# A change to a kernel

A Trainium2 kernel in Tile. Each change is traced through the code before it is run; then its result is given, and at the end why.

## The inputs

From the reference program:

~~~python
D_MODEL = 1024
BATCH = 1
SEQ = 1024
DEPTH = 2
PLE_DIM = 256
N_EVEN = (DEPTH + 1) // 2
N_ODD = DEPTH // 2
S5_WIDTH = D_MODEL // 2
S5_GROUP = 16
S5_GROUPS = S5_WIDTH // S5_GROUP
S5_STATE = 64
SB_HEAD_DIM = 64
SB_HEADS = (D_MODEL // 2) // SB_HEAD_DIM
SB_WIDTH = SB_HEADS * SB_HEAD_DIM
MIX_WIDTH = S5_WIDTH + SB_WIDTH
IN_WIDTH = S5_WIDTH + 3 * SB_WIDTH
Q_BLOCK = 128
POOL_WINDOWS = (2, 4, 8, 16)
POOL_GROUP = D_MODEL // len(POOL_WINDOWS)
D_FF = 4 * D_MODEL
EPS = 1e-6
DT_MIN = 1e-3
DT_MAX = 1e-1
kernel_name = "hybrid_s5_stickbreak_pool_trunk"
_first_inputs = setup_inputs
_narrow_inputs = setup_inputs
~~~

The reference program's inputs, by name, type and shape:

~~~text
x: float32 [1, 1024, 1024]
p: float32 [2, 1, 1024, 256]
ln_mix_even: float32 [1, 1024]
w_in_even: float32 [1, 1024, 2048]
s5_lambda_re: float32 [1, 32, 64]
s5_lambda_im: float32 [1, 32, 64]
s5_log_dt: float32 [1, 32]
s5_b_re: float32 [1, 32, 64, 16]
s5_b_im: float32 [1, 32, 64, 16]
s5_c_re: float32 [1, 32, 16, 64]
s5_c_im: float32 [1, 32, 16, 64]
s5_d: float32 [1, 512]
s5_w_glu: float32 [1, 512, 512]
sb_q_gain: float32 [1, 64]
sb_k_gain: float32 [1, 64]
w_out_even: float32 [1, 1024, 1024]
ln_mix_odd: float32 [1, 1024]
pool_w: float32 [1, 4, 256, 256]
pool_scale: float32 [1, 1024]
ln_mlp: float32 [2, 1024]
w_mlp_up: float32 [2, 1024, 4096]
w_mlp_down: float32 [2, 4096, 1024]
ln_ple: float32 [2, 1024]
w_ple_gate: float32 [2, 1024, 1024]
w_ple_up: float32 [2, 256, 1024]
~~~

## The kernel

This version passes the check below. Parts that the changes do not touch are left out, as marked.

~~~python
import math
from contextlib import ExitStack
import numpy as np
import concourse.bass as bass
import concourse.tile as tile
from concourse import mybir
from concourse.masks import make_identity
F32 = mybir.dt.float32
F32R = mybir.dt.float32r
BF16 = mybir.dt.bfloat16
I32 = mybir.dt.int32
AF = mybir.ActivationFunctionType
ALU = mybir.AluOpType
PSUM = bass.MemoryType.PSUM
P = 128
SEQ = 1024
HT = 512
# ... lines 18 to 25 left out
CST, CST_N = {}, 0
for _n, _w in (("ident", 128), ("sel", 32), ("selT", 128), ("mask", 128), ("corr", 64)):
# ... lines 28 to 30 left out
G_EVEN, G_ODD, G_POOL, G_MLP, G_PLE = 0, 8, 16, (24, 32), (40, 48)
class Kern:
    def __init__(self, ctx, tc, A):
# ... lines 34 to 40 stand in the diff
        if bufs is None:
            bufs = self.bufs.get(tag, 1)
# ... lines 43 to 48 stand in the diff
    def const(self, shape, name, dt=F32):
        return self.sb.tile(shape, dt, tag="c_" + name, name=name, bufs=1)
    def consts(self):
        nc, A, v = self.nc, self.A, self.nc.vector
# ... lines 53 to 55 left out
        self.ident, self.sel, self.selT = cut["ident"], cut["sel"], cut["selT"]
# ... lines 57 to 63 left out
        v.tensor_copy(out=self.identb, in_=cut["ident"])
        v.tensor_copy(out=self.maskb, in_=cut["mask"])
        self.qg = self.const([P, 2], "qg")
# ... lines 67 to 73 stand in the diff
        ap = b[0][0:shape[0], b[1]:b[1] + n]
        b[1] += n
        if dt != F32:
            ap = ap.bitcast(dt)
        if len(shape) > 2:
            names = "abcd"[:len(shape) - 1]
            ap = ap.rearrange(f"p ({' '.join(names)}) -> p {' '.join(names)}", **dict(zip(names, shape[1:])))
# ... lines 81 to 85 left out
    def exp_small(self, x, out):
# ... lines 87 to 91 left out
        v.tensor_scalar(out=k, in0=r, scalar1=1.0 / math.log(2.0), scalar2=MAGIC, op0=ALU.mult, op1=ALU.add)
        v.tensor_single_scalar(out=k, in_=k, scalar=-MAGIC, op=ALU.add)
        v.scalar_tensor_tensor(out=r, in0=k, scalar=-LN2_HI, in1=r, op0=ALU.mult, op1=ALU.add)
        v.scalar_tensor_tensor(out=r, in0=k, scalar=-LN2_LO, in1=r, op0=ALU.mult, op1=ALU.add)
        v.tensor_single_scalar(out=q, in_=r, scalar=1.0 / 5040, op=ALU.mult)
        for c in (720, 120, 24, 6, 2, 1):
            v.scalar_tensor_tensor(out=q, in0=q, scalar=1.0 / c, in1=r, op0=ALU.add, op1=ALU.mult)
        v.scalar_tensor_tensor(out=q, in0=q, scalar=1.0, in1=m, op0=ALU.add, op1=ALU.mult)
        v.tensor_single_scalar(out=k, in_=k, scalar=127.0, op=ALU.add)
# ... lines 101 to 103 left out
    def sincos_small(self, x, s, c):
        v = self.nc.vector
        k, r, r2, ps, pc, m, m1 = (self.s5_small(f"sc{i}") for i in range(7))
        ki = self.s5_small("sci").bitcast(I32)
        kj = self.s5_small("scj").bitcast(I32)
        v.tensor_scalar(out=k, in0=x, scalar1=2.0 / math.pi, scalar2=MAGIC, op0=ALU.mult, op1=ALU.add)
        v.tensor_single_scalar(out=k, in_=k, scalar=-MAGIC, op=ALU.add)
        for i, p in enumerate((PIO2_1, PIO2_2, PIO2_3)):
            v.scalar_tensor_tensor(out=r, in0=k, scalar=-p, in1=x if i == 0 else r, op0=ALU.mult, op1=ALU.add)
        v.tensor_tensor(out=r2, in0=r, in1=r, op=ALU.mult)
        v.tensor_single_scalar(out=ps, in_=r2, scalar=1.0 / 362880, op=ALU.mult)
        for a in (-1.0 / 5040, 1.0 / 120, -1.0 / 6):
            v.scalar_tensor_tensor(out=ps, in0=ps, scalar=a, in1=r2, op0=ALU.add, op1=ALU.mult)
        v.scalar_tensor_tensor(out=ps, in0=ps, scalar=1.0, in1=r, op0=ALU.add, op1=ALU.mult)
        v.tensor_single_scalar(out=pc, in_=r2, scalar=-1.0 / 3628800, op=ALU.mult)
        for a in (1.0 / 40320, -1.0 / 720, 1.0 / 24, -0.5):
            v.scalar_tensor_tensor(out=pc, in0=pc, scalar=a, in1=r2, op0=ALU.add, op1=ALU.mult)
        v.tensor_single_scalar(out=pc, in_=pc, scalar=1.0, op=ALU.add)
# ... lines 122 to 124 left out
        v.tensor_scalar(out=m1, in0=m, scalar1=-1.0, scalar2=1.0, op0=ALU.mult, op1=ALU.add)
# ... lines 126 to 137 left out
    def s5_params(self):
        nc, A = self.nc, self.A
# ... lines 140 to 152 left out
        S = self.s5_small
# ... lines 154 to 159 left out
        AR2 = self.s5t([P, 16, 2, 9])
        AI2 = self.s5t([P, 16, 2, 9])
# ... lines 162 to 179 left out
        v.tensor_tensor(out=fi, in0=t0, in1=t1, op=ALU.subtract)
# ... lines 181 to 183 left out
        for n in (1, 2, 4):
            br_ = AR[:, :, n:n + 1].to_broadcast([P, 16, n])
            bi_ = AI[:, :, n:n + 1].to_broadcast([P, 16, n])
            xr, xi = AR[:, :, 1:n + 1], AI[:, :, 1:n + 1]
            yr, yi = AR[:, :, n + 1:2 * n + 1], AI[:, :, n + 1:2 * n + 1]
            tt = tp[:, :, 0:n]
            mu(yr, xr, br_)
            mu(tt, xi, bi_)
            v.tensor_tensor(out=yr, in0=yr, in1=tt, op=ALU.subtract)
            mu(yi, xr, bi_)
            mu(tt, xi, br_)
            v.tensor_tensor(out=yi, in0=yi, in1=tt, op=ALU.add)
        g.tensor_copy(out=AR2[:, :, 1, :], in_=AR)
        g.tensor_copy(out=AI2[:, :, 1, :], in_=AI)
        self.mag8 = S("mag8")
# ... lines 199 to 203 left out
        for lv in range(9):
            yr, yi = S(f"rr{lv}"), S(f"ri{lv}")
            mu(yr, xr, xr)
            mu(t0, xi, xi)
            v.tensor_tensor(out=yr, in0=yr, in1=t0, op=ALU.subtract)
            v.scalar_tensor_tensor(out=yi, in0=xr, scalar=2.0, in1=xi, op0=ALU.mult, op1=ALU.mult)
            if lv >= 2:
                mu(t0, yr, yr)
                mu(t1, yi, yi)
                v.tensor_tensor(out=t0, in0=t0, in1=t1, op=ALU.add)
                v.tensor_scalar(out=t0, in0=t0, scalar1=-0.5, scalar2=1.5, op0=ALU.mult, op1=ALU.add)
                mu(yr, yr, t0)
                mu(yi, yi, t0)
                self.rot.append((yr, yi))
            xr, xi = yr, yi
        B2 = self.s5t([P, 16, 2, 16])
        tb = self.t([P, 16, 16], "t2", name="tb")
        fr_ = fr.unsqueeze(2).to_broadcast([P, 16, 16])
        fi_ = fi.unsqueeze(2).to_broadcast([P, 16, 16])
        mu(B2[:, :, 0, :], bre, fr_)
        mu(tb, bim, fi_)
        v.tensor_tensor(out=B2[:, :, 0, :], in0=B2[:, :, 0, :], in1=tb, op=ALU.subtract)
        mu(B2[:, :, 1, :], bim, fr_)
        mu(tb, bre, fi_)
        v.tensor_tensor(out=B2[:, :, 1, :], in0=B2[:, :, 1, :], in1=tb, op=ALU.add)
        self.AR2, self.AI2, self.B2 = AR2, AI2, B2
        self.turned = [self.s5t([P, 4, 2, 16]) for _ in range(3)]
        self.cmask = self.s5t([P, P])
        g.memset(self.cmask, 1.0)
# ... lines 233 to 239 stand in the diff
        ms = slice(4 * gt, 4 * gt + 4)
        for lv in range(7):
            n = 1 << lv
            er, ei = (x[:, ms].unsqueeze(2).to_broadcast([P, 4, n]) for x in self.rot[lv])
            xr, xi = co[:, :, 0:n], si[:, :, 0:n]
            yr, yi = co[:, :, n:2 * n], si[:, :, n:2 * n]
            tt = self.t([P, 2, 4, 64], "t2", name="tt")
            ta, tb = tt[:, 0, :, 0:n], tt[:, 1, :, 0:n]
            g.tensor_tensor(out=yr, in0=xr, in1=er, op=ALU.mult)
            g.tensor_tensor(out=ta, in0=xi, in1=ei, op=ALU.mult)
            g.tensor_tensor(out=yi, in0=xr, in1=ei, op=ALU.mult)
            g.tensor_tensor(out=tb, in0=xi, in1=er, op=ALU.mult)
# ... lines 252 to 261 stand in the diff
        neg = lambda o, i: g.tensor_single_scalar(out=o, in_=i, scalar=-1.0, op=ALU.mult)
        g.tensor_copy(out=BS[:, :, 1, :], in_=B2[:, :, 0, :])
        neg(BS[:, :, 0, :], B2[:, :, 1, :])
        g.tensor_copy(out=C2[:, :, 0, :], in_=cre)
# ... lines 266 to 285 stand in the diff
                    nc.tensor.matmul(pk[0:16, m], self.B2[rows, 4 * gt + m, ri, :],
                                     ca[rows, 2 * m + ri].rearrange("p j h -> p (j h)"),
                                     start=(ri == 0), stop=(ri == 1))
            nc.scalar.copy(out=kt[:, g2::2], in_=pk[0:16])
        k0 = kt[:, :, 0:16]
        dI = self.t([16, 8, 16], "t2", name="dI")
# ... lines 292 to 343 stand in the diff
        S = []
        for ri in range(2):
            a, b = t("ra"), t("rb")
            tt(v, a, V[ri], co, ALU.mult)
            tt(v, b, V[1 - ri], si, ALU.mult)
            tt(v, a, a, b, ALU.add if ri == 0 else ALU.subtract)
# ... lines 350 to 366 stand in the diff
                nc.tensor.matmul(py[:, m], U[:, gl], M[:, gl], start=True, stop=False)
                for ri in range(2):
                    nc.tensor.matmul(py[:, m], X[rows, ri, m, :],
                                     ca[rows, 2 * m + ri].rearrange("p j h -> p (j h)"),
# ... lines 371 to 381 stand in the diff
            nc.scalar.copy(out=hi, in_=src)
        else:
# ... lines 384 to 393 stand in the diff
        raw = self.t([P, 1024], tags[0], name="wr")
        hi, lo = (self.t([P, 1024], tags[1], F32R, name="w") for _ in range(2))
        self.nc.sync.dma_start(out=raw, in_=src)
        self.split(raw, hi, lo, hi_eng, self.wlo)
        return tuple(t.rearrange("p (k n) -> p k n", k=K) for t in (hi, lo))
    def gemm(self, ps, w, m, x):
        K = len(x)
        cs = slice(m * P, (m + 1) * P)
        for k in range(K):
            (wh, wl), (xh, xl) = (w[0][:, k, cs], w[1][:, k, cs]), x[k]
            for i, (a, b) in enumerate(((wh, xh), (wl, xh), (wh, xl))):
                self.nc.tensor.matmul(ps, a, b, start=(k == 0 and i == 0), stop=(k == K - 1 and i == 2))
    def gemm_wide(self, ps, w, x):
        for k in range(8):
            xh, xl = x[k]
            for i in range(3):
                for p, (wh, wl) in zip(ps, w):
                    a, b = ((wh, xh), (wl, xh), (wh, xl))[i]
                    self.nc.tensor.matmul(p, a[:, k], b, start=(k == 0 and i == 0), stop=(k == 7 and i == 2))
    def norm_add(self, hf, x, add_eng):
        nc = self.nc
        if self.acc[hf] is None:
            self.acc[hf] = self.t([P, HT], "t2", name="acc")
            nc.scalar.activation(out=self.acc[hf], in_=x, func=AF.Square)
        else:
            sq = self.t([P, HT], "t2", name="sq")
            nc.scalar.activation(out=sq, in_=x, func=AF.Square)
            e = nc.vector if add_eng == "v" else nc.gpsimd
            e.tensor_tensor(out=self.acc[hf], in0=self.acc[hf], in1=sq, op=ALU.add)
    def rsqrt(self, ps, n, out):
        nc, v = self.nc, self.nc.vector
        a = self.t([P, HT], "t2", name="ra")
        nc.scalar.activation(out=a, in_=ps, func=AF.Ln, bias=self.eps, scale=1.0 / n)
        nc.scalar.activation(out=out, in_=a, func=AF.Exp, scale=-0.5)
        nc.scalar.activation(out=a, in_=out, func=AF.Square)
        v.scalar_tensor_tensor(out=a, in0=ps, scalar=n * EPS, in1=a, op0=ALU.add, op1=ALU.mult)
# ... lines 430 to 436 stand in the diff
    def order(self, ins, after):
        if after is not None:
            self.tc.add_manual_dep(ins.ins, after.ins.name, mybir.DependencyInfo(
                mybir.DependencyClass.NoSync, mybir.DependencyReason.DATA), reason="order")
    def gained(self, x, gcol, hi, lo):
# ... lines 442 to 450 stand in the diff
        x = []
        for k in range(0, 8, 2):
            t = self.u([P, 2, HT], "x")
            self.order(self.nc.sync.dma_start(out=t, in_=self.A["x"][hf][:, k:k + 2, :]), after)
            x += [t[:, 0, :], t[:, 1, :]]
        return x
    def proj_u(self):
# ... lines 458 to 461 left out
        x = [[self.u([P, 2, HT], "x") for _ in range(4)] for hf in range(2)]
        load = lambda hf, k: nc.sync.dma_start(out=x[hf][k], in_=self.A["x"][hf][:, 2 * k:2 * k + 2, :])
        w = []
        for k in range(4):
            load(0, k)
            if k < 2:
                w.append(self.wload(self.A["w_in"][k], 8))
            for i in range(2):
                self.final(0, 2 * k + i, x[0][k][:, i, :], G_EVEN, "g")
        for j in (2, 3):
            w.append(self.wload(self.A["w_in"][j], 8))
# ... lines 473 to 479 stand in the diff
        for j in range(4):
            self.put_u(0, j, ps[j])
        for k in range(8):
            self.final(1, k, x[1][k // 2][:, k % 2, :], G_EVEN)
        for j in range(4):
            ps = self.p([P, HT], "mm")
            self.gemm(ps, w[j], 0, self.xg[1])
# ... lines 487 to 500 stand in the diff
                                     in0=sp(ps), in1=sp(self.r[hf]), op=ALU.mult)
    def qk_dst(self, which, hf, j):
        return (self.k if which else self.q)[hf][j // 2][:, j % 2, :]
# ... lines 504 to 510 stand in the diff
        nc.scalar.activation(out=sq, in_=d, func=AF.Square)
        nc.tensor.matmul(self.st[32 * j:32 * j + 32], self.sel, sq, start=True, stop=True)
        if j == 3:
# ... lines 514 to 520 stand in the diff
    def put_v(self, hf, j, ps):
# ... lines 522 to 548 stand in the diff
                    if last:
                        nc.tensor.matmul(pz[:, b1 - b0 - P:b1 - b0], self.identb, self.maskb, start=False, stop=True)
                    nc.scalar.copy(out=zs[:, n * N + b0:n * N + b1], in_=pz[:, 0:b1 - b0])
            v.tensor_single_scalar(out=na.bitcast(I32), in_=zs.bitcast(I32), scalar=-2147483648, op=ALU.bitwise_or)
            v.tensor_single_scalar(out=rz, in_=zs, scalar=0.0, op=ALU.max)
            nc.scalar.activation(out=na, in_=na, func=AF.Exp)
            nc.scalar.activation(out=na, in_=na, func=AF.Ln, bias=1.0)
# ... lines 556 to 576 stand in the diff
                    nc.scalar.copy(out=wT[:, k0 * P:k1 * P], in_=pt[:, 0:(k1 - k0) * P])
                else:
                    v.tensor_copy(out=wT[:, k0 * P:k1 * P], in_=pt[:, 0:(k1 - k0) * P])
            for n, o in enumerate(hs):
                head = 2 * pair + o
                for kb in range(nk):
                    self.last_pe = nc.tensor.matmul(self.avp[64 * o:64 * o + 64, i * P:(i + 1) * P],
                                                    self.v[kb // 2][:, kb % 2, head * 64:head * 64 + 64],
# ... lines 585 to 594 stand in the diff
                yield
            if n >= ahead:
                back(units[n - ahead])
                yield
    def glu(self):
        nc = self.nc
        with self.tc.high_priority():
            for k in range(4):
                self.last_act = nc.scalar.activation(out=self.Y[k], in_=self.Y[k], func=AF.Gelu_apprx_tanh)
                self.order(self.last_act, self.last_y)
            self.preload()
        yield
        w = [self.wload(self.A["w_glu"][i], 4) for i in range(2)]
        sp = lambda x: x.rearrange("p (t c) -> p t c", t=8)
        z = [self.u([P, 8, P], "z") for _ in range(4)]
        for hf in range(2):
            cs = slice(64 * hf, 64 * hf + 64)
            Yp = self.act(4, "Yp")
            for k in range(4):
                self.split(self.Y[k][:, :, cs], *(sp(x) for x in Yp[k]))
            for m in range(4):
                ps = self.p([P, HT], "mm")
                self.gemm(ps, w[m // 2], m % 2, Yp)
                copied = nc.scalar.copy(out=z[m][:, :, cs], in_=sp(ps))
                yield
        with self.tc.high_priority():
            for m in range(4):
                self.last_act = nc.scalar.activation(out=z[m], in_=z[m], func=AF.Sigmoid)
                self.order(self.last_act, copied)
            self.preload()
# ... lines 625 to 653 stand in the diff
                if self.r[hf] is None:
                    self.norm_end(hf)
                hi, lo = hid[hf][m]
                t = self.t([P, HT], "t2", name="relu")
                v.scalar_tensor_tensor(out=t, in0=ps, scalar=0.0, in1=self.r[hf], op0=ALU.max, op1=ALU.mult)
# ... lines 659 to 664 stand in the diff
            for m in range(8):
                ps = self.p([P, HT], "mm")
                self.gemm(ps, dn[m // 2], m % 2, hid[hf])
                v.tensor_tensor(out=h[hf][m], in0=h[hf][m], in1=ps, op=ALU.add)
                if f == 7:
                    self.final(hf, m, h[hf][m], G_PLE[i])
                yield
            if f == 7:
                self.r[hf] = None
    def ple_setup(self, i, hf):
        raw = self.t([P, 2, HT], "wr", name="pt")
        self.nc.sync.dma_start(out=raw, in_=self.A["p"][i, hf])
        hi, lo = self.u([P, 2, HT], "pth", F32R), self.u([P, 2, HT], "ptl", F32R)
        self.split(raw, hi, lo)
        return [(hi[:, k, :], lo[:, k, :]) for k in range(2)]
    def ple(self, i, halves, h):
        nc, v = self.nc, self.nc.vector
        pt = {hf: self.ple_setup(i, hf) for hf in halves}
        x = {hf: self.xg[hf] for hf in halves}
        for n in range(2):
            wu = self.wload(self.A["w_pu"][i, n], 2)
            for m in range(4):
                w = self.wload(self.A["w_gate"][i, 4 * n + m], 8)
                for hf in halves:
                    hk = h[hf][4 * n + m]
                    ps = self.p([P, HT], "mm")
                    self.gemm(ps, w, 0, x[hf])
# ... lines 692 to 698 stand in the diff
                    self.last_act = nc.scalar.activation(out=sg, in_=sg, func=AF.Sigmoid)
                    v.tensor_tensor(out=sg, in0=sg, in1=pu, op=ALU.mult)
                    v.tensor_tensor(out=hk, in0=hk, in1=sg, op=ALU.add)
# ... lines 702 to 708 stand in the diff
    def pool(self, hf, h):
        nc, v = self.nc, self.nc.vector
        xg = self.xg[hf]
        self.preload()
        for m in range(8):
            gi = m // 2
            w = 2 << gi
            ps = self.p([P, HT], "mm")
            if m % 4 == 0:
                pw = self.wload(self.A["pool_w"][m // 4], 4)
            wt = [t[:, 2 * (gi % 2):2 * (gi % 2) + 2] for t in pw]
            self.gemm(ps, wt, m % 2, xg[2 * gi:2 * gi + 2])
            if m == 0:
                self.norm_end(hf)
            z = self.t([P, 16 + HT], "t2", name="pz")
            if hf == 0:
                nc.gpsimd.memset(z[:, 0:16], 0.0)
            else:
                nc.scalar.copy(out=z[:, 0:16], in_=self.halo[:, m, :])
            v.tensor_tensor(out=z[:, 16:], in0=ps, in1=self.r[hf], op=ALU.mult)
            if hf == 0:
                nc.scalar.copy(out=self.halo[:, m, :], in_=z[:, HT:])
            cur, d = z, 1
            for lv in range(gi + 1):
                nx = self.t([P, 16 + HT], "t2", name="win")
                v.tensor_tensor(out=nx[:, 2 * d - 1:], in0=cur[:, 2 * d - 1:], in1=cur[:, d - 1:16 + HT - d], op=ALU.add)
# ... lines 735 to 737 left out
            v.scalar_tensor_tensor(out=cur[:, 16:], in0=cur[:, 16:], scalar=1.0 / w, in1=z[:, 16:],
                                   op0=ALU.mult, op1=ALU.subtract)
            v.scalar_tensor_tensor(out=h[m], in0=cur[:, 16:], scalar=self.gain[:, G_POOL + m:G_POOL + m + 1], in1=h[m],
                                   op0=ALU.mult, op1=ALU.add)
            self.final(hf, m, h[m], G_MLP[1])
            yield
        self.r[hf] = None
    def preload(self):
        load = lambda: self.nc.scalar.preload_act_table_set("natural_log_exp_and_others")
        if self.last_act is None:
            return load()
        with self.tc.issue_after(self.last_act.ins):
            load()
    def build(self):
        nc, v = self.nc, self.nc.vector
        self.acc, self.av, self.pair_end, self.last_act = {}, {}, {}, None
        self.xg, self.r = [None, None], [None, None]
        self.wlo = "v"
        self.preload()
# ... lines 757 to 794 stand in the diff
            run(self.mlp(0, f, (0, 1), h))
        self.halo = self.const([P, 8, 16], "halo")
        run(self.ple(0, (0,), h))
        ple_b = self.ple(0, (1,), h)
# ... lines 799 to 805 stand in the diff
        run(self.mlp(1, 1, (0,), h))
        run(self.mlp(1, 0, (1,), h))
        run(self.mlp(1, 1, (1,), h))
# ... lines 809 to 814 stand in the diff
def run(gen):
    for _ in gen:
        pass
def weaving(main, bg, rate):
    due = 0.0
    for at in main:
        due += rate
        while due >= 1.0:
            next(bg, None)
            due -= 1.0
        yield at
def weave(main, bg, rate):
    run(weaving(main, bg, rate))
def _layout(inp):
    f = {k: np.asarray(a) for k, a in inp.items()}
    c = np.ascontiguousarray
    col = lambda a: a.reshape(-1, P).T
    A = {}
    def cols(w, n):
        k = w.shape[0] // P
        return c(w.reshape(k, P, -1, n).transpose(2, 1, 0, 3).reshape(-1, P, k * n))
    A["x"] = c(f["x"][0].T.reshape(8, P, 2, HT).transpose(2, 1, 0, 3))
# ... lines 837 to 843 stand in the diff
    A["w_pu"] = np.stack([cols(w, 512) for w in f["w_ple_up"]])
    A["pool_w"] = c(f["pool_w"][0].reshape(2, 2, 2, P, 256).transpose(0, 3, 1, 2, 4).reshape(2, P, 1024))
    st = lambda a: a.reshape(16, 2, 64, -1).transpose(1, 2, 0, 3).reshape(P, -1)
    ld = np.broadcast_to(f["s5_log_dt"][0][:, None], (32, 64))
    A["s5par"] = c(np.concatenate([st(f["s5_lambda_re"][0]), st(f["s5_lambda_im"][0]), st(ld)], 1))
    A["s5b"] = c(np.stack([st(f["s5_b_re"][0]), st(f["s5_b_im"][0])], 1).reshape(P, 2, 16, 16))
    A["s5c"] = c(np.stack([st(f[n][0].transpose(0, 2, 1)) for n in ("s5_c_re", "s5_c_im")], 1).reshape(P, 2, 16, 16))
    A["d16"] = c(f["s5_d"][0].reshape(32, 16).T)
    two = lambda a: np.concatenate([a, a])[:, None]
    A["gain"] = c(np.concatenate(
        [col(f["ln_mix_even"][0]), col(f["ln_mix_odd"][0]), col(f["pool_scale"][0]), col(f["ln_mlp"][0]), col(f["ln_mlp"][1]),
         col(f["ln_ple"][0]), col(f["ln_ple"][1]), two(f["sb_q_gain"][0]), two(f["sb_k_gain"][0])], 1))
    cst = np.zeros((P, CST_N), np.float32)
    put = lambda n, a: cst.__setitem__((slice(None), slice(CST[n][0], CST[n][0] + CST[n][1])), a)
    i = np.arange(P)
    put("ident", np.eye(P))
    sel = np.zeros((P, 32))
    sel[i, i // 64] = 1
    put("sel", sel)
    selT = np.zeros((P, P))
    for j in range(4):
        selT[32 * j + i // 64, i] = 1
    put("selT", selT)
    put("mask", np.where(i[None, :] < i[:, None], 0.0, NEG))
    corr = np.ones((4, 16))
    for g in range(4):
        w = 2 << g
        corr[g, :w] = w / (np.arange(w) + 1.0)
    put("corr", np.broadcast_to(corr.reshape(1, 64), (P, 64)))
    A["cst"] = cst
    return A
def kernel(**inputs):
    import concourse.bacc as _bacc
    from concourse.bass_utils import run_bass_kernel_spmd as _run
    nc = _bacc.Bacc("TRN2", target_bir_lowering=False, num_devices=1)
    arrays, A = {}, {}
    for name, a in _layout(inputs).items():
        arrays["in_" + name] = a
        A[name] = nc.dram_tensor("in_" + name, a.shape, mybir.dt.from_np(a.dtype), kind="ExternalInput").ap()
    A["out"] = nc.dram_tensor("out_h", (8, P, SEQ), F32, kind="ExternalOutput").ap()
# ... lines 884 to 887 left out
    got = np.asarray(r.results[0]["out_h"])
    return np.ascontiguousarray(got.reshape(1024, SEQ).T)[None]
~~~

## The check

Each version is built for the chip and then run in the instruction-level simulator with its race detector on. The run must end, and the outputs must be finite and agree with the reference within bounds. A version can fail by a data race, a semaphore race, a deadlock, NaN or inf, wrong values, a read of memory that it has not written, or a refusal by the build. The simulator fills memory that was never written with NaN and refuses most reads of bytes that still belong to an earlier tile. Tile gives a tile its slot at its first write; tiles of one tag take their slots in the order in which the code first writes them, while other ready work may be reordered; a deadlock over slots is found when the kernel is built.

## Change 1, to the kernel above

~~~diff
--- before.py
+++ after.py
@@ -34,7 +34,7 @@
         self.tc, self.nc, self.A = tc, tc.nc, A
         self.sb = ctx.enter_context(tc.tile_pool(name="sb", bufs=1))
         self.ps = ctx.enter_context(tc.tile_pool(name="ps", bufs=1, space=PSUM))
-        self.bufs = dict(t2=7, u=36, r0=1, r1=1, wr=2, wh=8, mm=2, b1=6)
+        self.bufs = dict(t2=7, u=28, at=8, r0=1, r1=1, wr=2, wh=8, mm=2, z=2, b=2, av=1, st=1)
         self.n = 0
     def t(self, shape, tag, dt=F32, name=None, bufs=None):
         self.n += 1
@@ -43,6 +43,8 @@
         return self.sb.tile(shape, dt, tag=tag, name=f"{name or tag}_{self.n}", bufs=bufs)
     def u(self, shape, name, dt=F32):
         return self.t(shape, "u", dt, name)
+    def a(self, shape, name, dt=F32):
+        return self.t(shape, "at", dt, name)
     def p(self, shape, tag, dt=F32):
         self.n += 1
         return self.ps.tile(shape, dt, tag=tag, name=f"{tag}_{self.n}", bufs=self.bufs[tag])
@@ -67,7 +69,7 @@
         v.tensor_single_scalar(out=self.qg[:, 0:1], in_=self.gain[:, 56:57], scalar=0.125, op=ALU.mult)
         v.tensor_copy(out=self.qg[:, 1:2], in_=self.gain[:, 57:58])
     def s5_block(self):
-        self.blk = [[self.u([P, 1024], "s5blk"), 0] for _ in range(4)]
+        self.blk = [[self.t([P, 1024], "wh", name="s5blk"), 0] for _ in range(4)]
     def s5t(self, shape, dt=F32):
         n = int(np.prod(shape[1:]))
         b = next(b for b in self.blk if b[1] + n <= 1024)
@@ -233,7 +235,7 @@
         g.memset(self.cmask[:, 0:1], 0.0)
     def s5_tables(self, gt):
         g = self.nc.gpsimd
-        tab = self.u([P, 2, 4, P], "tab")
+        tab = self.a([P, 2, 4, P], "tab")
         co, si = tab[:, 0], tab[:, 1]
         g.memset(co[:, :, 0:1], 1.0)
         g.memset(si[:, :, 0:1], 0.0)
@@ -252,10 +254,23 @@
             g.tensor_tensor(out=yr, in0=yr, in1=ta, op=ALU.subtract)
             g.tensor_tensor(out=yi, in0=yi, in1=tb, op=ALU.add)
         return tab
-    def s5_products(self, gt):
+    def s5_prod(self, gt, x, xs, j0, name, e):
+        ms = slice(4 * gt, 4 * gt + 4)
+        out = self.a([P, 8, 8, 16], name)
+        for lo in (0, 4):
+            sl = slice(lo, lo + 4)
+            tmp = self.t([P, 4, 8, 16], "t2", name=name + "t")
+            wide = lambda t: t.rearrange("p m r h -> p (m r) h")[:, sl].unsqueeze(2).to_broadcast([P, 4, 8, 16])
+            pw = lambda t: t[:, ms, :, j0:j0 + 8].rearrange("p m r j -> p (m r) j")[:, sl].unsqueeze(3).to_broadcast([P, 4, 8, 16])
+            e.tensor_tensor(out=out[:, sl], in0=wide(x), in1=pw(self.AR2), op=ALU.mult)
+            e.tensor_tensor(out=tmp, in0=wide(xs), in1=pw(self.AI2), op=ALU.mult)
+            e.tensor_tensor(out=out[:, sl], in0=out[:, sl], in1=tmp, op=ALU.add)
+        return out
+    def s5_pass(self, gt):
         nc = self.nc
         v, g = nc.vector, nc.gpsimd
         ms = slice(4 * gt, 4 * gt + 4)
+        Y = self.Y[gt]
         B2 = self.B2[:, ms]
         BS, C2, CS = self.turned
         cre, cim = self.cc[:, 0, ms], self.cc[:, 1, ms]
@@ -266,20 +281,13 @@
         neg(C2[:, :, 1, :], cim)
         neg(CS[:, :, 0, :], cim)
         neg(CS[:, :, 1, :], cre)
-        def prod(x, xs, j0, name, e):
-            out = self.u([P, 8, 8, 16], name)
-            tmp = self.u([P, 8, 8, 16], name + "t")
-            X = x.rearrange("p m r h -> p (m r) h").unsqueeze(2).to_broadcast([P, 8, 8, 16])
-            XS = xs.rearrange("p m r h -> p (m r) h").unsqueeze(2).to_broadcast([P, 8, 8, 16])
-            pw = lambda t: t[:, ms, :, j0:j0 + 8].rearrange("p m r j -> p (m r) j").unsqueeze(3).to_broadcast([P, 8, 8, 16])
-            e.tensor_tensor(out=out, in0=X, in1=pw(self.AR2), op=ALU.mult)
-            e.tensor_tensor(out=tmp, in0=XS, in1=pw(self.AI2), op=ALU.mult)
-            e.tensor_tensor(out=out, in0=out, in1=tmp, op=ALU.add)
-            return out
-        ca = prod(C2, CS, 0, "ca", g)
-        kt = self.u([16, 8, P], "kt")
+        ca = self.s5_prod(gt, C2, CS, 0, "ca", g)
+        vs = self.s5_prod(gt, B2, BS, 1, "vs", v)
+        yield
+        tab = self.s5_tables(gt)
+        kt = self.a([16, 8, P], "kt")
         for g2 in range(2):
-            pk = self.p([P, 4, P], "b1")
+            pk = self.p([P, 4, P], "z")
             rows = slice(64 * g2, 64 * g2 + 64)
             for m in range(4):
                 for ri in range(2):
@@ -292,52 +300,48 @@
         v.tensor_tensor(out=dI, in0=self.ident[0:16, 0:16].unsqueeze(1).to_broadcast([16, 8, 16]),
                         in1=self.d16[:, 8 * gt:8 * gt + 8].unsqueeze(2).to_broadcast([16, 8, 16]), op=ALU.mult)
         v.tensor_tensor(out=k0, in0=k0, in1=dI, op=ALU.add)
-        M = self.u([P, 8, P], "M")
+        M = self.a([P, 8, P], "M")
         g.memset(M, 0.0)
         for s in range(8):
             r = 7 - s
             nc.sync.dma_start(out=M[16 * r:16 * r + 16, :, 16 * s:P], in_=kt[:, :, 0:P - 16 * s])
-        vs = prod(B2, BS, 1, "vs", v)
-        VT = self.u([P, 8, P], "VT")
+        yield
+        VT = self.a([P, 8, P], "VT")
         for hb in range(2):
-            pt = self.p([P, 4, P], "b1")
+            pt = self.p([P, 4, P], "z")
             for i in range(4):
                 nc.tensor.transpose(pt[:, i], vs[:, 4 * hb + i].rearrange("p r h -> p (r h)"), self.ident)
             nc.scalar.copy(out=VT[:, 4 * hb:4 * hb + 4], in_=pt)
-        return ca, M, VT
-    def s5_turn_u(self, us):
-        nc = self.nc
-        uT = self.u([P, 8, 8, 16], "uT")
+        yield
+        uT = self.a([P, 8, 8, 16], "uT")
         for hb in range(2):
-            pt = self.p([P, 4, P], "b1")
+            pt = self.p([P, 4, P], "z")
             for i in range(4):
-                nc.tensor.transpose(pt[:, i], us[:, 4 * hb + i, :], self.ident)
+                nc.tensor.transpose(pt[:, i], Y[:, 4 * hb + i, :], self.ident)
             r1 = 7 - 4 * hb
             dst = uT[:, :, r1 - 3:r1 + 1, :][:, :, ::-1, :].rearrange("p g r h -> p r g h")
             nc.scalar.copy(out=dst, in_=pt.rearrange("p r (g h) -> p r g h", h=16))
-        U = self.u([P, 8, P], "U")
+        yield
+        U = self.a([P, 8, P], "U")
         for hb in range(2):
-            pt = self.p([P, 4, P], "b1")
+            pt = self.p([P, 4, P], "z")
             for i in range(4):
                 nc.tensor.transpose(pt[:, i], uT[:, 4 * hb + i].rearrange("p r h -> p (r h)"), self.ident)
             nc.scalar.copy(out=U[:, 4 * hb:4 * hb + 4], in_=pt)
-        return U
-    def s5_pass(self, gt, U, ca, M, VT, tab, Y):
-        nc = self.nc
-        v, g = nc.vector, nc.gpsimd
-        ms = slice(4 * gt, 4 * gt + 4)
+        yield
         co, si = tab[:, 0], tab[:, 1]
         mg = self.t([P, 4, P], "t2", name="mg")
         g.tensor_tensor(out=mg, in0=self.cmask.unsqueeze(1).to_broadcast([P, 4, P]),
                         in1=self.mag8[:, ms].unsqueeze(2).to_broadcast([P, 4, P]), op=ALU.mult)
         V = []
         for ri in range(2):
-            pv = self.p([P, 4, P], "b1")
+            pv = self.p([P, 4, P], "z")
             for gl in range(8):
                 m, g2 = gl // 2, gl % 2
                 nc.tensor.matmul(pv[64 * g2:64 * g2 + 64, m], VT[:, 2 * m + ri, 64 * g2:64 * g2 + 64], U[:, gl],
                                  start=True, stop=True)
             V.append(pv)
+        yield
         t = lambda nm: self.t([P, 4, P], "t2", name=nm)
         fl = lambda x: x.rearrange("p m c -> p (m c)")
         tt = lambda e, o, a, b, op: e.tensor_tensor(out=o, in0=a, in1=b, op=op)
@@ -350,17 +354,19 @@
             s = t("rs")
             v.tensor_tensor_scan(out=fl(s), data0=fl(mg), data1=fl(a), initial=0.0, op0=ALU.mult, op1=ALU.add)
             S.append(s)
-        X = self.u([P, 2, 4, P], "X")
+            yield
+        X = self.a([P, 2, 4, P], "X")
         g.memset(X[:, :, :, 0:1], 0.0)
         n = P - 1
         for ri in range(2):
             o, b = X[:, ri, :, 1:], t("rb")[:, :, 0:n]
             tt(v, o, S[ri][:, :, 0:n], co[:, :, 0:n], ALU.mult)
-            tt(v, b, S[1 - ri][:, :, 0:n], si[:, :, 0:n], ALU.mult)
+            tt(g, b, S[1 - ri][:, :, 0:n], si[:, :, 0:n], ALU.mult)
             tt(v, o, o, b, ALU.subtract if ri == 0 else ALU.add)
-        yT = self.u([P, 8, 8, 16], "yT")
+            yield
+        yT = self.a([P, 8, 8, 16], "yT")
         for g2 in range(2):
-            py = self.p([P, 4, P], "b1")
+            py = self.p([P, 4, P], "z")
             rows = slice(64 * g2, 64 * g2 + 64)
             for m in range(4):
                 gl = 2 * m + g2
@@ -371,11 +377,13 @@
                                      start=False, stop=(ri == 1))
             nc.scalar.copy(out=yT[:, :, g2::2, :].rearrange("p t g h -> p g t h"),
                            in_=py.rearrange("p g (t h) -> p g t h", h=16))
+        yield
         for hb in range(2):
-            pt = self.p([P, 4, P], "b1")
+            pt = self.p([P, 4, P], "z")
             for i in range(4):
                 nc.tensor.transpose(pt[:, i], yT[:, 4 * hb + i].rearrange("p g h -> p (g h)"), self.ident)
             self.last_y = nc.scalar.copy(out=Y[:, 4 * hb:4 * hb + 4, :], in_=pt)
+        yield
     def split(self, src, hi, lo, hi_eng="a", lo_eng="v"):
         nc = self.nc
         if hi_eng == "a":
@@ -384,10 +392,10 @@
             nc.vector.tensor_copy(out=hi, in_=src)
         e = nc.vector if lo_eng == "v" else nc.gpsimd
         e.tensor_tensor(out=lo, in0=src, in1=hi.bitcast(F32), op=ALU.subtract)
-    def act(self, K, name):
+    def act(self, K, name, tag="u"):
         out = []
         for k in range(0, K, 2):
-            hi, lo = self.u([P, 2, HT], name + "h", F32R), self.u([P, 2, HT], name + "l", F32R)
+            hi, lo = (self.t([P, 2, HT], tag, F32R, name + e) for e in "hl")
             out += [(hi[:, i, :], lo[:, i, :]) for i in range(2)]
         return out
     def wload(self, src, K, tags=("wr", "wh"), hi_eng="a"):
@@ -430,7 +438,7 @@
         v.tensor_scalar(out=a, in0=a, scalar1=-0.5 / n, scalar2=1.5, op0=ALU.mult, op1=ALU.add)
         v.tensor_tensor(out=out, in0=out, in1=a, op=ALU.mult)
     def norm_end(self, hf):
-        ps = self.p([P, HT], "b1")
+        ps = self.p([P, HT], "st")
         self.nc.tensor.matmul(ps, self.ones, self.acc[hf], start=True, stop=True)
         self.r[hf] = self.t([P, HT], f"r{hf}")
         self.rsqrt(ps, 1024.0, self.r[hf])
@@ -442,9 +450,9 @@
         g = self.gain[:, gcol:gcol + 1]
         self.nc.scalar.activation(out=hi, in_=x, func=AF.Copy, scale=g)
         self.nc.vector.scalar_tensor_tensor(out=lo, in0=x, scalar=g, in1=hi.bitcast(F32), op0=ALU.mult, op1=ALU.subtract)
-    def final(self, hf, k, x, gcol, add_eng="v"):
+    def final(self, hf, k, x, gcol, add_eng="v", tag="u"):
         if k == 0:
-            self.acc[hf], self.xg[hf] = None, self.act(8, "xg")
+            self.acc[hf], self.xg[hf] = None, self.act(8, "xg", tag)
         self.gained(x, gcol + k, *self.xg[hf][k])
         self.norm_add(hf, x, add_eng)
     def load_x(self, hf, after=None):
@@ -473,7 +481,7 @@
         self.consts()
         for k in range(4):
             load(1, k)
-        ps = [self.p([P, HT], "b1") for _ in range(4)]
+        ps = [self.p([P, HT], tag) for tag in "zzbb"]
         self.gemm_wide(ps[0:2], w[0:2], self.xg[0])
         self.norm_end(0)
         self.gemm_wide(ps[2:4], w[2:4], self.xg[0])
@@ -487,14 +495,16 @@
             if j == 0:
                 self.norm_end(1)
             self.put_u(1, j, ps)
-    def proj(self, halves, m0, put):
-        w = [self.wload(self.A["w_in"][m0 + j], 8) for j in range(4)]
-        for hf in halves:
-            for j in range(4):
-                ps = self.p([P, HT], "mm")
-                self.gemm(ps, w[j], 0, self.xg[hf])
-                put(hf, j, ps)
-                yield
+    def proj(self, hf, m0, put):
+        load = lambda j: self.wload(self.A["w_in"][m0 + j], 8)
+        w = [load(0), load(1)]
+        for j in range(4):
+            ps = self.p([P, HT], "mm")
+            self.gemm(ps, w[j], 0, self.xg[hf])
+            put(hf, j, ps)
+            if j < 2:
+                w.append(load(j + 2))
+            yield
     def put_u(self, hf, j, ps):
         sp = lambda x: x.rearrange("p (c t) -> p c t", t=8)
         self.nc.vector.tensor_tensor(out=self.Y[j][:, :, 64 * hf:64 * hf + 64].rearrange("p t c -> p c t"),
@@ -504,7 +514,7 @@
     def put_qk(self, which, hf, j, ps):
         nc, v = self.nc, self.nc.vector
         if j == 0:
-            self.st = self.p([P, HT], "b1")
+            self.st = self.p([P, HT], "st")
         sq = self.t([P, HT], "t2", name="sq")
         d = self.qk_dst(which, hf, j)
         v.tensor_tensor(out=d, in0=ps, in1=self.r[hf], op=ALU.mult)
@@ -514,7 +524,7 @@
             r = self.t([P, HT], "t2", name="rq")
             self.rsqrt(self.st, 64.0, r)
             for i in range(4):
-                pb = self.p([P, HT], "b1")
+                pb = self.p([P, HT], "b")
                 nc.tensor.matmul(pb, self.selT[32 * i:32 * i + 2], r[32 * i:32 * i + 2], start=True, stop=True)
                 d = self.qk_dst(which, hf, i)
                 v.scalar_tensor_tensor(out=d, in0=d, scalar=self.qg[:, which:which + 1], in1=pb, op0=ALU.mult, op1=ALU.mult)
@@ -522,27 +532,27 @@
         nc = self.nc
         t = self.t([P, HT], "t2", name="vT")
         nc.vector.tensor_tensor(out=t, in0=ps, in1=self.r[hf], op=ALU.mult)
-        pt = self.p([P, 4, P], "b1")
+        pt = self.p([P, 4, P], "b")
         for i in range(4):
             nc.tensor.transpose(pt[:, i], t[:, i * P:(i + 1) * P], self.ident)
         for i in range(2):
             nc.scalar.copy(out=self.v[2 * hf + i][:, :, j * P:(j + 1) * P], in_=pt[:, 2 * i:2 * i + 2])
-    def attention(self, hf):
+    def attention(self):
         nc, v = self.nc, self.nc.vector
-        self.av[hf] = []
-        heads = ((0, 1),) if hf == 0 else ((0,), (1,))
-        units = [(pair, i, hs) for pair in range(4) for i in range(4) for hs in heads]
+        self.av = [[], []]
+        units = [(hf, pair, i, hs) for hf in range(2) for pair in range(4) for i in range(4)
+                 for hs in (((0, 1),), ((0,), (1,)))[hf]]
         state = {}
         def front(unit):
-            pair, i, hs = unit
+            hf, pair, i, hs = unit
             nk = 4 * hf + i + 1
             N = nk * P
-            zs, na, rz = (self.u([P, SEQ], nm)[:, 0:len(hs) * N] for nm in ("zs", "na", "rz"))
+            zs, na, rz = (self.a([P, SEQ], nm)[:, 0:len(hs) * N] for nm in ("zs", "na", "rz"))
             for n, o in enumerate(hs):
                 rows = slice(64 * o, 64 * o + 64)
                 for b0 in range(0, N, HT):
                     b1 = min(N, b0 + HT)
-                    pz = self.p([P, HT], "b1")
+                    pz = self.p([P, HT], "z")
                     last = b1 == N
                     nc.tensor.matmul(pz[:, 0:b1 - b0], self.q[hf][pair // 2][rows, pair % 2, i * P:(i + 1) * P],
                                      self.k[b0 // HT][pair // 2][rows, pair % 2, 0:b1 - b0], start=True, stop=not last)
@@ -556,21 +566,21 @@
             for n in range(len(hs)):
                 rev = slice((n + 1) * N - 1, n * N - 1 if n else None, -1)
                 v.tensor_tensor_scan(out=rz[:, rev], data0=na[:, rev], data1=rz[:, rev], initial=0.0, op0=ALU.add, op1=ALU.add)
-            v.tensor_tensor(out=zs, in0=zs, in1=rz, op=ALU.subtract)
+            nc.gpsimd.tensor_tensor(out=zs, in0=zs, in1=rz, op=ALU.subtract)
             nc.scalar.activation(out=zs, in_=zs, func=AF.Exp)
             state[unit] = zs, na
         def back(unit):
-            pair, i, hs = unit
+            hf, pair, i, hs = unit
             nk = 4 * hf + i + 1
             if i == 0 and hs[0] == 0:
-                self.avp = self.p([P, HT], "b1")
+                self.avp = self.p([P, HT], "av")
                 if pair % 2 == 0:
-                    self.avs = self.u([P, 2, HT], "av")
+                    self.av[hf] += self.act(2, "av")
             zs, wT = state.pop(unit)
             n_all = len(hs) * nk
             for k0 in range(0, n_all, 4):
                 k1 = min(n_all, k0 + 4)
-                pt = self.p([P, HT], "b1")
+                pt = self.p([P, HT], "b")
                 for kb in range(k0, k1):
                     nc.tensor.transpose(pt[:, (kb - k0) * P:(kb - k0 + 1) * P], zs[:, kb * P:(kb + 1) * P], self.ident)
                 if k0 == 0:
@@ -585,10 +595,8 @@
                                                     wT[:, (n * nk + kb) * P:(n * nk + kb + 1) * P],
                                                     start=(kb == 0), stop=(kb == nk - 1))
             if i == 3 and hs[-1] == 1:
-                nc.scalar.copy(out=self.avs[:, pair % 2, :], in_=self.avp)
-                self.av[hf].append(self.avs[:, pair % 2, :])
-                self.pair_end[hf, pair] = self.last_pe
-        ahead = 3 if hf else 2
+                self.split(self.avp, *self.av[hf][pair])
+        ahead = 3
         for n in range(len(units) + ahead):
             if n < len(units):
                 front(units[n])
@@ -625,29 +633,31 @@
         for m in range(4):
             nc.vector.tensor_tensor(out=self.Y[m], in0=self.Y[m], in1=z[m], op=ALU.mult)
         yield
-    def mixed(self, hf):
-        mix = self.act(8, "mix")
+    def out_s5(self, hf, h):
+        mix = self.act(4, "mix")
         for m in range(4):
             nat = lambda x: x.rearrange("p (c t) -> p t c", t=8)
             self.split(self.Y[m][:, :, 64 * hf:64 * hf + 64], *(nat(x) for x in mix[m]))
-        for m in range(4):
-            self.split(self.av[hf][m], *mix[4 + m])
-        return mix
-    def w_out(self, hf, mix, h):
+        yield from self.w_out(0, hf, mix, h)
+    def w_out(self, part, hf, mix, h):
         for n in range(8):
-            w = self.wload(self.A["w_out"][n], 8)
+            if n % 2 == 0:
+                w = self.wload(self.A["w_out"][4 * part + n // 2], 4)
             ps = self.p([P, HT], "mm")
-            self.gemm(ps, w, 0, mix)
+            self.gemm(ps, w, n % 2, mix)
             self.nc.vector.tensor_tensor(out=h[n], in0=h[n], in1=ps, op=ALU.add)
-            self.final(hf, n, h[n], G_MLP[0])
+            if part == 1:
+                self.final(hf, n, h[n], G_MLP[0])
             yield
-    def mlp(self, i, f, halves, h):
+    def mlp(self, i, f, halves, h, tag="at"):
         nc, v = self.nc, self.nc.vector
-        up = [self.wload(self.A["w_up"][i, 4 * f + m], 8) for m in range(4)]
+        load = lambda m: self.wload(self.A["w_up"][i, 4 * f + m], 8)
+        n_up = 2 if tag == "wh" else 4
+        up = [load(m) for m in range(n_up)]
         hid = {}
         for hf in halves:
             x = self.xg[hf]
-            hid[hf] = self.act(4, "hid")
+            hid[hf] = self.act(4, "hid", tag)
             for m in range(4):
                 ps = self.p([P, HT], "mm")
                 self.gemm(ps, up[m], 0, x)
@@ -659,6 +669,8 @@
                 nc.scalar.activation(out=hi, in_=t, func=AF.Square)
                 nc.scalar.activation(out=t, in_=t, func=AF.Square)
                 nc.gpsimd.tensor_tensor(out=lo, in0=t, in1=hi.bitcast(F32), op=ALU.subtract)
+                if m + n_up < 4:
+                    up.append(load(m + n_up))
                 yield
         dn = [self.wload(self.A["w_down"][i, 4 * f + n], 4) for n in range(4)]
         for hf in halves:
@@ -692,7 +704,7 @@
                     if self.r[hf] is None:
                         self.preload()
                         self.norm_end(hf)
-                    pu = self.p([P, HT], "b1")
+                    pu = self.p([P, HT], "z")
                     self.gemm(pu, wu, m, pt[hf])
                     sg = self.t([P, HT], "t2", name="sg")
                     v.tensor_tensor(out=sg, in0=ps, in1=self.r[hf], op=ALU.mult)
@@ -702,7 +714,7 @@
                     if i == 1:
                         nc.sync.dma_start(out=self.A["out"][4 * n + m, :, hf * HT:(hf + 1) * HT], in_=hk)
                     else:
-                        self.final(hf, 4 * n + m, hk, G_ODD)
+                        self.final(hf, 4 * n + m, hk, G_ODD, tag="at")
                     yield
         for hf in halves:
             self.r[hf] = None
@@ -757,38 +769,35 @@
         self.Y = [self.u([P, 8, P], "Y") for _ in range(4)]
         self.proj_u()
         self.s5_params()
-        def s5_all():
-            for gt in range(4):
-                tab = self.s5_tables(gt)
-                pr = self.s5_products(gt)
-                yield
-                U = self.s5_turn_u(self.Y[gt])
-                self.s5_pass(gt, U, *pr, tab, self.Y[gt])
-                yield
-            yield from self.glu()
-        s5 = s5_all()
+        s5 = chain(*(self.s5_pass(gt) for gt in range(4)))
         self.k, self.q, self.v = [[], []], [[], []], []
         def kvq(hf):
             self.k[hf] = [self.u([P, 2, HT], "k") for _ in range(2)]
-            yield from self.proj((hf,), 8, lambda *a: self.put_qk(1, *a))
+            yield from self.proj(hf, 8, lambda *a: self.put_qk(1, *a))
             self.v += [self.u([P, 2, HT], "v") for _ in range(2)]
-            yield from self.proj((hf,), 12, self.put_v)
+            yield from self.proj(hf, 12, self.put_v)
             self.q[hf] = [self.u([P, 2, HT], "q") for _ in range(2)]
-            yield from self.proj((hf,), 4, lambda *a: self.put_qk(0, *a))
-        weave(kvq(0), s5, 0.5)
-        attA = self.attention(0)
-        weave(weaving(kvq(1), s5, 0.25), attA, 2.5)
-        weave(attA, s5, 0.5)
+            yield from self.proj(hf, 4, lambda *a: self.put_qk(0, *a))
+        att = self.attention()
+        h = [None, None]
+        weave(kvq(0), s5, 2)
+        b = kvq(1)
+        weave(steps(b, 4), s5, 2)
+        weave(weaving(b, s5, 2), att, 2)
+        self.r = [None, None]
         run(s5)
-        self.r = [None, None]
+        weave(self.glu(), att, 1.5)
         self.wlo = "g"
-        attB = self.attention(1)
-        h = [self.load_x(0), None]
-        weave(self.w_out(0, self.mixed(0), h[0]), attB, 4)
-        run(attB)
-        run(self.mlp(0, 0, (0,), h))
-        h[1] = self.load_x(1, self.last_pe)
-        run(self.w_out(1, self.mixed(1), h[1]))
+        for hf in range(2):
+            h[hf] = self.load_x(hf)
+            weave(self.out_s5(hf, h[hf]), att, 1.5)
+        weave(self.w_out(1, 0, self.av[0], h[0]), att, 3)
+        solo = self.mlp(0, 0, (0,), h, "wh")
+        weave(steps(solo, 4), att, 4)
+        run(att)
+        run(steps(solo, 4))
+        run(self.w_out(1, 1, self.av[1], h[1]))
+        run(solo)
         run(self.mlp(0, 1, (0, 1), h))
         run(self.mlp(0, 0, (1,), h))
         for f in range(2, 8):
@@ -799,7 +808,7 @@
         run(steps(ple_b, 2))
         run(self.pool(0, h[0]))
         run(ple_b)
-        solo = self.mlp(1, 0, (0,), h)
+        solo = self.mlp(1, 0, (0,), h, "u")
         run(steps(solo, 4))
         run(self.pool(1, h[1]))
         run(solo)
@@ -809,6 +818,9 @@
         for f in range(2, 8):
             run(self.mlp(1, f, (0, 1), h))
         run(self.ple(1, (0, 1), h))
+def chain(*gens):
+    for gen in gens:
+        yield from gen
 def steps(gen, n):
     for _ in range(n):
         yield next(gen)
@@ -837,7 +849,7 @@
     A["p"] = c(f["p"][:, 0].transpose(0, 2, 1).reshape(2, 2, P, 2, HT).transpose(0, 3, 2, 1, 4))
     A["w_in"] = cols(f["w_in_even"][0], 128)
     A["w_glu"] = cols(f["s5_w_glu"][0], 256)
-    A["w_out"] = cols(f["w_out_even"][0], 128)
+    A["w_out"] = np.concatenate([cols(w, 256) for w in f["w_out_even"][0].reshape(2, 512, 1024)])
     A["w_up"] = np.stack([cols(w, 128) for w in f["w_mlp_up"]])
     A["w_down"] = np.stack([np.concatenate([cols(b, 256) for b in w.reshape(8, 512, 1024)]) for w in f["w_mlp_down"]])
     A["w_gate"] = np.stack([cols(w, 128) for w in f["w_ple_gate"]])
~~~

### Trace

1. The diff, hunk by hunk.
 - `bufs`: `u` goes 36 to 28, `at=8` is new, and `b1=6` becomes `z=2, b=2, av=1, st=1`.
 - `a()` allocates from `at`. `s5_block` moves from `u` to `wh`.
 - `s5_tables`, the products, `kt`, `M`, `VT`, `uT`, `U`, `X`, `yT` move to `at`. The products use half-width `t2` temporaries.
 - `s5_products`, `s5_turn_u` and `s5_pass` merge into one generator with yields. One X multiply moves to `g`.
 - `act` and `final` take a tag. `norm_end` and `put_qk` use `st`; `put_v` and `pb` use `b`.
 - `proj` loads weights two ahead.
 - `attention` covers both halves, `ahead = 3`, tiles in `at`, PSUM in `z`, `b`, `av`. The subtract moves to gpsimd, and `av` is split directly.
 - `w_out` is split into two parts, with a matching layout. `mlp` takes a tag and an optional two-ahead load. `ple` uses `z`.
 - `build` reweaves everything; `chain` is added.

2. Space: 28 + 8 slots equal the old 36, with the same largest tile [P,1024]. PSUM tags sum to mm 2 + z 2 + b 2 + av 1 + st 1 = 8 banks, the number the Trainium skill's PSUM page gives per partition. No growth.

3. `wh` slots: do the 4 `s5blk` tiles starve the weights? `proj_u` holds 4 weights × 2 = 8, all read before `s5_params` in code order. Afterwards 4 remain for weights. `w = [load(0), load(1)]` takes 4; `load(j + 2)` follows gemm j, whose finish frees two. It closes on `w.append(load(j + 2))` coming after `self.gemm(ps, w[j], ...)`.

4. New operands: the gpsimd ops read `zs`, `rz`, `S`, `tab`, all SBUF, so no PSUM reaches GpSimd. `self.split(self.avp, ...)` uses Scalar and, with `wlo`, the split default `lo_eng="v"`, so both engines may read PSUM. Legal.

5. One s5 pass in `at` alone: ca, vs, tab, kt, M, VT, uT, U make 8; X and yT make 10. `kt` dies after the M DMAs, `vs` after VT, `uT` after U, so X and yT find slots. Alone this works.

6. Schedule of the weave. One `s5_pass` yields 12 times: after vs, M, VT, uT, U, V, two S, two X, yT, end. `kvq(0)` has 12 yields at rate 2, giving 24 s5 steps: passes 0 and 1. `weave(steps(b, 4), s5, 2)` gives 8 more, to yield 8 of pass 2. Then `weave(weaving(b, s5, 2), att, 2)` gives, per trip, one kvq step, two s5 steps, two attention steps:
 - trip 1: v j=0; pass 2 X; fronts 0, 1.
 - trip 2: v j=1; pass 2 yT and end; front 2, front 3.
 - trip 3: v j=2; pass 3 ca, vs, then tab, kt, M; back(0), front 4.
 - trip 4: v j=3; pass 3 VT, uT; back(1), front 5.
 The attention order follows from `ahead = 3`: front(3), yield, back(0), yield, front(4), and so on.

7. Order of first writes in `at` from there: X2, zs0 na0 rz0, zs1 na1 rz1, yT2, zs2 na2 rz2, zs3 na3 rz3, ca3, vs3, tab3, kt3, M3, zs4 and on. Each unit keeps `zs` and `na` until its back, since `state[unit] = zs, na` and `zs, wT = state.pop(unit)` make `na` the target of the copies. `rz` dies inside front.

8. Is rz1 stuck? Holders: ca2, M2, U2, X2, zs0, na0, zs1, na1 = 8. The `py` matmuls release the first four; they need two `z` banks, whose earlier users (pz of fronts 0 and 1) are already copied out. They need no later `at` tile. Not stuck.

9. Is rz3 stuck? Holders are zs0..zs3 and na0..na3 = 8. Slot relief needs back(0), which the code writes later, but other ready work may be reordered. back(0)'s `pt` in `b` follows the `pt` of v j=2, which reads that step's `vT` in `t2`. That `vT` precedes all pass 3 `t2` tiles, because trip 3 runs the kvq step first. So back(0) can run early and frees zs0 and na0. This one is released.

10. Next, ca3, vs3, tab3. After back(0), live: zs1, na1, zs2, na2, zs3, na3 = 6. rz3 comes and goes. ca3 makes 7, vs3 makes 8. tab3 needs a ninth. ca3 is read by the `pk` and `py` matmuls and vs3 by the VT transposes; ca3 cannot go before yT's `py`, which needs X. vs3's transposes write `z` tiles in code order after `pk`, and `pk` drains into `kt`, behind tab3 in `at`. The remaining relief is back(1), which releases zs1 and na1; back(2) and back(3) come after it in `b`.

11. Can back(1) run early, as back(0) did? Its `pt = self.p([P, HT], "b")` comes after trip 4's v j=3, whose `put_v` takes `pt = self.p([P, 4, P], "b")`. Tiles of `b` are first written in code order, so back(1)'s transpose waits for the v j=3 transpose. That one reads `t = self.t([P, HT], "t2", name="vT")`. In `t2` order this vT follows everything trip 3's s5 steps wrote, including the `tt` tiles in `s5_tables`.

12. Does `tt` need tab3? Its first write is `g.tensor_tensor(out=ta, in0=xi, in1=ei, ...)`, where `xi` is `si[:, :, 0:n]`, a slice of `tab`. The first write of `tab` is `g.memset(co[:, :, 0:1], 1.0)`. So `tt` cannot be first written until tab3 has its slot.

13. The cycle: tab3 waits for a slot in `at`, freed by back(1); back(1) waits in `b` behind v j=3's `pt`; that waits for vT3 in `t2`; vT3 waits in `t2` behind `tt`; `tt` reads tab3. Could the s5 `tmp` tiles matter? They precede `tt` and ca3 and vs3 have slots, so they clear; the chain does not rest on them. Every link is a per-tag order or a data dependency, so no choice of schedule escapes.

14. Remaining places. The `w_out` rearrangement: rows split 2 × 512, `cols(w, 256)` gives 4 tiles each, matching `4 * part + n // 2`. `solo` with tag `wh` uses two live weights plus 4 hid tiles, 8 in all. `X` written by `v`, `b` by `g`, is joined by a data dependency that Tile orders.

15. Weighing: values, operand legality and space show no fault. The slot cycle in step 13 involves only printed lines and comes at build, before any run, so it would be met first. The forecast is a deadlock over slots at pass 3's `tab`.

Verdict before the run: it deadlocks (chance of passing: 7 in 100).

### Result

The version deadlocked.

~~~text
DeadlockException: Deadlock detected!
Tile tab_374_2231 (needed by I-2232, InstMemset from kernel.py::240) is waiting for a slot of tag 'at' of pool 'sb' (bufs=8); all of that tag's slots are held by ca_368_2213, na_340_2036, na_356_2136, na_361_2155, vs_371_2222, zs_339_2035, zs_355_2135, zs_360_2154.
Tile z_394_2329 (needed by I-2330, InstMatmult from kernel.py::557) is waiting for a slot of tag 'z' of pool 'ps' (bufs=2); all of that tag's slots are held by z_383_2284, z_384_2294.
Tile mm_468_2707 (needed by I-2708, InstMatmult from kernel.py::413) is waiting for a slot of tag 'mm' of pool 'ps' (bufs=2); all of that tag's slots are held by mm_396_2345, mm_456_2642.
Tile w_494_2855 (needed by I-2858, InstTensorTensor from kernel.py::394) is waiting for a slot of tag 'wh' of pool 'sb' (bufs=8); all of that tag's slots are held by s5blk_71_443, s5blk_72_444, s5blk_73_445, w_441_2582, w_442_2583, w_490_2848, w_491_2849, w_493_2854.
Tile wr_589_3339 (needed by I-3342, InstDMACopy from kernel.py::404) is waiting for a slot of tag 'wr' of pool 'sb' (bufs=2); all of that tag's slots are held by wr_492_2853, wr_572_3255.
If the tiles on a line above must be live at the same time, raise bufs= for their tag or give some of them another tag.
  line 896, in kernel: with tile.TileContext(nc) as tc:
~~~

## Trying a fix

Step 13 found it: `tab_374` waits in `at`, whose eight slots hold `ca_368`, `vs_371` and three zs/na pairs. Tracing all 48 s5 steps before attention breaks it. The same slip in `wh`: four hid tiles, dn2 and dn3 fill eight slots before `w_out(1, 1, ...)`; six solo steps free dn2.

~~~diff
--- before.py
+++ after.py
@@ -781,8 +781,8 @@
         att = self.attention()
         h = [None, None]
-        weave(kvq(0), s5, 2)
+        weave(kvq(0), s5, 3)
         b = kvq(1)
-        weave(steps(b, 4), s5, 2)
-        weave(weaving(b, s5, 2), att, 2)
+        weave(steps(b, 4), s5, 3)
+        weave(b, att, 2)
         self.r = [None, None]
         run(s5)
@@ -796,5 +796,5 @@
         weave(steps(solo, 4), att, 4)
         run(att)
-        run(steps(solo, 4))
+        run(steps(solo, 6))
         run(self.w_out(1, 1, self.av[1], h[1]))
         run(solo)
~~~

Rate 3 gives 36 + 12 = 48 s5 steps, so no `tab` or `pv` stands between fronts and backs. Attention still takes 16 steps beside `b`, which leaves the later weave counts unchanged. After six solo steps `wh` holds four hid tiles, dn3 and one weight pair: eight. The risk is `u`, which is filled to 28 at several places and briefly needs 29 in `w_out(1, 0, ...)`, where the next gemm can release the `av` tiles. A pass is likelier than not. Chance of passing: 77 in 100.

The patched version passed the check.

The run confirms that no deadlock is left in the patched version and that its outputs agree with the reference; it was not run on a chip. The patch removes the slot cycle. It gives up interleaving the end of S5 pass 2 and all of pass 3 with attention in the code. The projection stays interleaved with both. The longer `steps(solo, 6)` was not tested alone, so the `wh` fault rests on the code.

## Why change 1 failed

The rule comes from the check's text: a tile takes a slot at its first write, and tiles of one tag are first written in code order. So a wait in `at` can pass through `b` and `t2` back to itself.

The message names no `b` or `t2` wait, so those links are read from the code. In the kernel that first passed, these tiles came from the 36-slot `u` tag.

The `wh` fault, which no run showed, has the same rule: a slot whose last reader stands behind a later `mm` tile cannot serve the weight which that tile needs. Before the change, `mlp` took its `hid` tiles from `u`, outside `wh`.

On a chip. The build stops while the instructions are being ordered, so no program exists and nothing reaches a chip.

The trace in hindsight. Steps 10 to 13 decided it. Step 10's eight holders, "zs1, na1, zs2, na2, zs3, na3" with ca3 and vs3, are the eight in the message, and step 9's early back(0) is confirmed.

Step 3 says "4 remain for weights"; at the stop `wh` held three `s5blk` tiles and five weight tiles, so five.

Step 14 says "two live weights plus 4 hid tiles, 8 in all". That covers only the up phase: `dn` loads four weights, eight tiles, beside four `hid` tiles, 12 for eight slots. With `w_out(1, 1, ...)` between the halves of `solo`, the code gives a second deadlock, which no run showed.

Step 4's "with `wlo`" is wrong, though its conclusion holds: `self.split(self.avp, *self.av[hf][pair])` takes the default `lo_eng="v"`, and it is `wload` that passes `self.wlo`.

Step 3's count of live `s5blk` tiles turns on left-out lines of `s5_params`. The deadlock did not test the `w_out` layout or the values; the patched version, which keeps that layout, passed.

To carry over. When generators woven together share one tag, list at each trip the tiles held across yields against `bufs`. Then follow each step that could release a slot back through the data it reads and the code order of every other tag it uses; it is a deadlock if every such step has a path that leads back to the waiting tile.
